# A change to a kernel

A Trainium2 kernel in raw Bass. Each change is traced through the code before it is run; then its result is given, and at the end why.

## The inputs

From the reference program:

~~~python
D_MODEL = 1024
BATCH = 1
SEQ = 1024
DEPTH = 1
D_MIX = D_MODEL
C_CONV = D_MIX // 2
V_HEAD = 64
N_HEADS = (D_MIX - C_CONV) // V_HEAD
QK_NOPE = 64
QK_ROPE = 32
QK_HEAD = QK_NOPE + QK_ROPE
Q_LORA = D_MODEL // 4
KV_LORA = D_MODEL // 8
CONV_K = 31
CONV_PAD = CONV_K // 2
D_FF = 256 * ((8 * D_MODEL // 3 + 255) // 256)
N_MOD = 9
W_IN_COLS = 2 * C_CONV + Q_LORA + KV_LORA + QK_ROPE
ROPE_THETA = 10000.0
Q_BLOCK = 128
EPS = 1e-6
kernel_name = "hybrid_conv_mla_macaron_adaln_encoder"
_drawn_inputs = setup_inputs
def setup_inputs(seed: int = 0) -> dict:
    key = jax.random.key(seed)
    ks = jax.random.split(key, 24)
    def w(k, shape, fan_in):
        return jax.random.normal(k, shape, jnp.float32) * (fan_in ** -0.5)
    def gain(k, shape):
        return 1.0 + 0.01 * jax.random.normal(k, shape, jnp.float32)
    def bias(k, shape):
        return 0.01 * jax.random.normal(k, shape, jnp.float32)
    L = DEPTH
    return {
        "x": jax.random.normal(ks[0], (BATCH, SEQ, D_MODEL), jnp.float32),
        "c": jax.random.normal(ks[1], (BATCH, D_MODEL), jnp.float32),
        "positions": jnp.broadcast_to(jnp.arange(SEQ, dtype=jnp.int32), (BATCH, SEQ)),
        "w_ada": w(ks[2], (L, D_MODEL, N_MOD * D_MODEL), D_MODEL),
        "b_ada": bias(ks[3], (L, N_MOD * D_MODEL)),
        "ffn1_wg": w(ks[4], (L, D_MODEL, D_FF), D_MODEL),
        "ffn1_wu": w(ks[5], (L, D_MODEL, D_FF), D_MODEL),
        "ffn1_wd": w(ks[6], (L, D_FF, D_MODEL), D_FF),
        "w_in": w(ks[7], (L, D_MODEL, W_IN_COLS), D_MODEL),
        "g_q_lat": gain(ks[8], (L, Q_LORA)),
        "g_kv_lat": gain(ks[9], (L, KV_LORA)),
        "w_q_up": w(ks[10], (L, Q_LORA, N_HEADS * QK_HEAD), Q_LORA),
        "w_kv_up": w(ks[11], (L, KV_LORA, N_HEADS * (QK_NOPE + V_HEAD)), KV_LORA),
        "g_q_head": gain(ks[12], (L, QK_HEAD)),
        "g_k_head": gain(ks[13], (L, QK_HEAD)),
        "conv_w": w(ks[14], (L, CONV_K, 1, C_CONV), CONV_K),
        "conv_b": bias(ks[15], (L, C_CONV)),
        "g_conv_ln": gain(ks[16], (L, C_CONV)),
        "b_conv_ln": bias(ks[17], (L, C_CONV)),
        "w_out": w(ks[18], (L, D_MIX, D_MODEL), D_MIX),
        "ffn2_wg": w(ks[19], (L, D_MODEL, D_FF), D_MODEL),
        "ffn2_wu": w(ks[20], (L, D_MODEL, D_FF), D_MODEL),
        "ffn2_wd": w(ks[21], (L, D_FF, D_MODEL), D_FF),
        "g_final": gain(ks[22], (L, D_MODEL)),
    }
def setup_inputs(seed=0):
    import zlib
    import numpy as np
    out = dict(_drawn_inputs(seed))
    spreads = {}
    factors = {'b_ada': 4.855,
     'g_q_lat': 8.0,
     'g_kv_lat': 8.0,
     'g_q_head': 8.0,
     'g_k_head': 8.0,
     'conv_b': 8.0,
     'g_conv_ln': 8.0,
     'b_conv_ln': 8.0,
     'g_final': 5.628}
    for name, (base, spread) in spreads.items():
        noise = np.random.default_rng([zlib.crc32(name.encode()), seed]).standard_normal(out[name].shape)
        drawn = base * np.exp(spread * noise) if base else spread * noise
        out[name] = __import__('jax').numpy.asarray(drawn.astype(out[name].dtype))
    for name, factor in factors.items():
        out[name] = (out[name] * factor).astype(out[name].dtype)
    return out
~~~

## The kernel

This version passes the check below. Parts that the changes do not touch are left out, as marked.

~~~python
from contextlib import ExitStack
import numpy as np
import concourse.bass as bass
from concourse import mybir
from concourse.alu_op_type import AluOpType as ALU
ACT = mybir.ActivationFunctionType
AX_X = mybir.AxisListType.X
F32 = mybir.dt.float32
F32R = mybir.dt.float32r
I32 = mybir.dt.int32
P = 128
HALF = 512
EPS = 1e-6
HI, LO = 0, 1
PASSES = ((HI, HI), (HI, LO), (LO, HI))
def build(nc, A, out):
    D = A["x"].shape[2]
    S = A["x"].shape[1]
# ... lines 19 to 21 left out
    NH = S // HALF
    THALF = NT // NH
# ... lines 24 to 26 left out
    CH = A["conv_b"].shape[1]
    CONV_K = A["conv_w"].shape[1]
    QL, KVL = A["g_q_lat"].shape[1], A["g_kv_lat"].shape[1]
    QK = A["g_q_head"].shape[1]
    NHD = A["w_q_up"].shape[2] // QK
    VH = (D - CH) // NHD
    NOPE = A["w_kv_up"].shape[2] // NHD - VH
    ROPE = QK - NOPE
# ... lines 35 to 50 left out
    with ExitStack() as ctx:
        def sem(name):
            return ctx.enter_context(nc.semaphore(name))
# ... lines 54 to 66 left out
        KB = 1024
        ident = sb("ident", [P, P])
        ones = sb("ones", [P, P])
        CC = CH // P
        V_BADA, V_C = 0, N_MOD * KC
        V_CB = V_C + KC
        V_LG, V_LB = V_CB + CC, V_CB + 2 * CC
        V_GQ, V_GKV = V_CB + 3 * CC, V_CB + 3 * CC + QL // P
        NV = V_GKV + KVL // P
        vect = sb("vect", [P, NV])
        silu_c = sb("silu_c", [P, KC])
        modc = sb("modc", [P, N_MOD * KC])
        stat = sb("stat", [P, 4 * NT])
        zstat = sb("zstat", [P, 6 * NT])
        mhalf = sb("mhalf", [P, 2 * NT])
# ... lines 82 to 88 stand in the diff
            [("ac", [P, CC, ACW], F32), ("wq", [P, 2, QL // P, NHD * QK], F32R), ("kr", [P, NT, ROPE], F32),
             ("cs", [P, NT, ROPE], F32), ("cw", [P, CC, CONV_K + 2], F32), ("grot", [P, 2, ROPE], F32),
             ("rqk", [P, NT, 2 * NHD], F32)],
            [("_ac2", [P, CC, ACW], F32), ("prod", [P, 2, S], F32)])
        xh, xl, ada01, qn, kn, vn, vs, wo = region(
            64 * KB, [("xh", [P, KC, S], F32R), ("xl", [P, KC, S], F32R)],
            [("ada01", [P, 2, KC, D], F32)],
            [("qn", [P, NT, NHD, QK], F32), ("kn", [P, NT, NHD, NOPE], F32), ("vn", [P, NT, NHD, VH], F32),
             ("vs", [P, 2, NT, VA], F32)],
            [("wo", [P, KC, 2, D], F32R)])
        X = (xh, xl)
        W1, _w0, WDL, E0, E1, sq, rt = region(
            32 * KB, [("W1", [P, CPG, 2, 2, KC, P], F32R)],
            [("_w0", [P, 2, 2, KC, P], F32R), ("WDL", [P, CPG, 2, D], F32R)],
            [("E0", [P, NT, HALF], F32), ("E1", [P, NT, HALF], F32)],
            [("sq", [P, 2, NHD * (QK + NOPE)], F32), ("rt", [P, 4, NT, NHD, ROPE // 2], F32),
            ])
        EX = (E0, E1)
        AT, XS, wl, czh, czl, qkT, _x4, mixT = region(
# ... lines 108 to 110 left out
            [("qkT", [P, 2, 2, 2, S], F32R)],
            [("_x4", [P, NT // 2, D], F32), ("mixT", [P, 2, 2, KC, P], F32R)])
        CZ = (czh, czl)
        rawg, rawu, rawd, vec, wqr, _u2, latb, _g3, _u3, wkv, slot, qs, _s2, att, wor = region(
# ... lines 115 to 117 left out
            [("_g3", [P, KC, GW], F32), ("_u3", [P, KC, GW], F32), ("wkv", [P, 2, NHD * 2 * NOPE], F32R)],
            [("slot", [P, 2, NT, QK], F32), ("qs", [P, NT, 2 * NHD], F32), ("_s2", [P, 384], F32), ("att", [P, NT, NHD, VH], F32)],
            [("wor", [P, 2, D], F32)])
        wkr = rawu[:].rearrange("p k n -> p (k n)")[:, 0:NHD * 2 * NOPE]
# ... lines 122 to 129 left out
        tmp = sb("tmp", [P, 2, HALF])
        grow = sb("grow", [P, D])
        ps = ctx.enter_context(nc.psum_tensor("ps", [P, 8, HALF], F32))
# ... lines 133 to 155 left out
        class Norm:
            def __init__(self, before, banks, first_slot=0):
                self.tiles, self.units = before * NT, before * NH * KC
# ... lines 159 to 171 left out
            return g
        ns = [Norm(0, ((2, 3, 4, 5, 6), (4, 5, 6))), Norm(1, ((2, 3, 7), (4, 5, 6)), THALF), Norm(2, ((2, 3, 7), (4, 5, 6)))]
        FINAL = 3 * NT
        fs = [ffn_sems("ffn1"), ffn_sems("ffn2")]
        U = gate_up_sems("glu")
        h_saved, h_back = sem("h_saved"), [sem(f"h_back{n}") for n in range(2)]
        small_in, lat_in = sem("small_in"), [sem("lat_in0"), sem("lat_in1")]
        up_in = [sem("wq_in"), sem("wkv_in")]
        pads, pos_ok, trig_ok, cw_ok = sem("pads"), sem("pos_ok"), sem("trig_ok"), sem("cw_ok")
        wl_hi, wl_lo, lat_mm, z_sq, z_rstd = (sem(n) for n in (
            "wl_hi", "wl_lo", "lat_mm", "z_sq", "z_rstd"))
        z_turned, z_hi, z_lo = sem("z_turned"), sem("z_hi"), sem("z_lo")
        up_scaled, up_hi, up_lo, up_mm, up_out = (sem(n) for n in ("up_scaled", "up_hi", "up_lo", "up_mm", "up_out"))
        qk_sq, qk_sum_t, qk_sum, qk_rstd, rope = (sem(n) for n in ("qk_sq", "qk_sum_t", "qk_sum", "qk_rstd", "rope"))
        grot_in, dve_step, cs_ok, tap0, rot_step = sem("grot_in"), sem("dve_step"), sem("cs_ok"), sem("tap0"), sem("rot_step")
# ... lines 187 to 193 stand in the diff
        ln_mean, ln_mm, ln_act, ln_pool, ln_dve = (sem(n) for n in ("ln_mean", "ln_mm", "ln_act", "ln_pool", "ln_dve"))
        wo_in, wo_scaled, wo_hi, wo_lo = [sem("wo_in0"), sem("wo_in1")], sem("wo_scaled"), sem("wo_hi"), sem("wo_lo")
        mix_hi, mix_lo, mix_mm, mix_added = sem("mix_hi"), sem("mix_lo"), sem("mix_mm"), sem("mix_added")
        gfin_in, o_ok = sem("gfin_in"), sem("o_ok")
        def sp_load_gu(e, f, w, g):
            if not (isinstance(g, int) and g == 0):
                e.wait_ge(f.gu_lo, g * (2 * CPG))
            e.dma_start(rawg[:], w[0][:, :, bass.ds(g * GW, GW)]).then_inc(f.g_in, 16)
            e.dma_start(rawu[:], w[1][:, :, bass.ds(g * GW, GW)]).then_inc(f.u_in, 16)
        def sp_load_d(e, f, w, g):
            if not (isinstance(g, int) and g == 0):
                e.wait_ge(f.d_lo, g * CPG)
            e.dma_start(rawd[:], w[2][:, bass.ds(g * CPG, CPG), :]).then_inc(f.d_in, 16)
        def act_hi_gu(e, f, g, c, gate_free, ms=(0, 1), arrived=None):
            for m in ms:
# ... lines 209 to 212 left out
                e.activation(W1[:, c, m, HI], raw[:, :, c * P:(c + 1) * P], ACT.Copy).then_inc(f.gu_hi, 1)
        def dve_lo_gu(e, f, g, c, m):
            raw = (rawg, rawu)[m]
            e.wait_ge(f.gu_hi, g * (2 * CPG) + (2 * c + m + 1))
            e.tensor_tensor(W1[:, c, m, LO], raw[:, :, c * P:(c + 1) * P], W1[:, c, m, HI].bitcast(F32),
                            ALU.subtract).then_inc(f.gu_lo, 1)
        def dve_scale_d(e, f, g):
            e.wait_ge(f.d_in, g * 16 + 16)
            for c in range(CPG):
                e.scalar_tensor_tensor(out=rawd[:, c], in0=rawd[:, c], scalar=0.5, in1=grow[:], op0=ALU.mult,
                                       op1=ALU.mult).then_inc(f.d_scaled, 1)
        def act_hi_d(e, f, g, wd=WD):
            for c in range(CPG):
                e.wait_ge(f.d_scaled, g * CPG + c + 1)
                e.activation(wd[:, c, HI], rawd[:, c], ACT.Copy).then_inc(f.d_hi, 1)
        def dve_lo_d(e, f, g, wd=WD, cs=range(CPG)):
            for c in cs:
                e.wait_ge(f.d_hi, g * CPG + c + 1)
                e.tensor_tensor(wd[:, c, LO], rawd[:, c], wd[:, c, HI].bitcast(F32), ALU.subtract).then_inc(f.d_lo, 1)
        STEPS = [(0, 0), (0, 1), (1, 0), (1, 1)]
        FIRST_STEPS = [(0, 0), (1, 0), (0, 1), (1, 1)]
        def pe_gateup(e, f, n, g, first=False, after={}, ahead=KC):
            for s, (c, h) in enumerate(FIRST_STEPS if first else STEPS):
                if not (first and s < 2):
                    e.wait_ge(f.mul, g * 4 + s - 1)
                for m in range(2):
                    e.wait_ge(f.gu_lo, g * (2 * CPG) + (2 * c + m + 1))
                    bank = 2 * (s % 2) + m
                    k = 0
                    for kc in range(KC):
                        if first and s % 2 == 0 and m == 0:
                            e.wait_ge(x_lo, n.units + h * KC + kc + 1)
                        for wx, xx in PASSES:
                            mm = e.matmul(ps[:, bank], W1[:, c, m, wx, kc], X[xx][:, kc, h * HALF:(h + 1) * HALF],
                                          start=(k == 0), stop=(k == 3 * KC - 1))
                            k += 1
                        if first and s == 0 and m == 0 and ahead + kc < KC:
                            pe_turn_unit(e, n, ahead + kc)
                        place = m * KC + kc
                        if first and s == 1 and place % 3 < 2 and place < 3 * KC // 2:
# ... lines 253 to 256 left out
        def act_silu(e, f, n, g, s):
# ... lines 258 to 260 left out
            else:
                e.wait_ge(x_lo, n.units + NH * KC)
            e.activation(tmp[:, s % 2], ps[:, 2 * (s % 2)], ACT.Silu).then_inc(f.silu, 1)
        def dve_hidden(e, f, g, par, s, steps=STEPS):
            c, h = steps[s]
            tok = slice(h * HALF, (h + 1) * HALF)
            e.wait_ge(f.silu, g * 4 + s + 1)
            e.tensor_tensor(tmp[:, s % 2], ps[:, 2 * (s % 2) + 1], tmp[:, s % 2], ALU.mult).then_inc(f.mul, 1)
            e.wait_ge(f.mul, g * 4 + s + 1)
            e.tensor_copy(AT[:, par, c, HI, tok], tmp[:, s % 2]).then_inc(f.a_hi, 1)
            e.wait_ge(f.a_hi, g * 4 + s + 1)
            e.tensor_tensor(AT[:, par, c, LO, tok], tmp[:, s % 2], AT[:, par, c, HI, tok].bitcast(F32),
                            ALU.subtract).then_inc(f.a_lo, 1)
        DB = 3
        def pe_down(e, f, g, par, ks, wd=WD):
            for k in ks:
# ... lines 277 to 285 left out
                for c in range(CPG):
                    for wx, ax in PASSES:
                        mm = e.matmul(ps[:, 4 + k % DB], AT[:, par, c, ax, t * P:(t + 1) * P],
                                      wd[:, c, wx, h * HALF:(h + 1) * HALF], start=(n == 0), stop=(n == 3 * CPG - 1))
                        n += 1
                mm.then_inc(f.down_mm, 1)
        def dve_add(e, f, g, ks):
            for k in ks:
                t, h = divmod(k, 2)
                e.wait_ge(f.down_mm, g * (2 * NT) + k + 1)
                dst = H[:, t, h * HALF:(h + 1) * HALF]
# ... lines 297 to 303 left out
        def act_scale_row(e, n, t):
            e.wait_ge(rms_inv, n.tiles + t + 1)
            e.activation(XS[:, n.slot(t)], H[:, t], ACT.Copy, scale=stat[:, 2 * NT + t:2 * NT + t + 1]).then_inc(scaled, 1)
        def act_norm(e, n, shift, scale, ready, before_unit, before_rows):
# ... lines 308 to 313 left out
            for u in range(KC):
                before_unit(u)
                act_modulate(e, n, shift, scale, u)
# ... lines 317 to 322 left out
            for u in range(KC, 2 * KC):
                act_modulate(e, n, shift, scale, u)
        def pool_rstd(e, base):
            for t in range(NT):
                e.wait_ge(sumsq, base + t + 1)
                e.tensor_scalar(stat[:, NT + t:NT + t + 1], stat[:, t:t + 1], 1.0 / D, EPS, ALU.mult, ALU.add)\
# ... lines 329 to 343 left out
        def act_modulate(e, n, shift, scale, u):
# ... lines 345 to 348 left out
            e.activation(tmp[:, u % 2], ps[:, n.banks[h][kc % len(n.banks[h])]], ACT.Identity,
                         bias=modc[:, shift * KC + kc:shift * KC + kc + 1],
                         scale=modc[:, scale * KC + kc:scale * KC + kc + 1]).then_inc(modulated, 1)
        def dve_cut_x(e, n, units):
            for u in units:
                h, kc = divmod(u, KC)
                tok = slice(h * HALF, (h + 1) * HALF)
                e.wait_ge(modulated, n.units + u + 1)
                e.tensor_copy(xh[:, kc, tok], tmp[:, u % 2]).then_inc(x_hi, 1)
                e.wait_ge(x_hi, n.units + u + 1)
                e.tensor_tensor(xl[:, kc, tok], tmp[:, u % 2], xh[:, kc, tok].bitcast(F32), ALU.subtract)\
# ... lines 360 to 365 left out
        def dve_ada_piece(e, v, kc, src=None):
# ... lines 367 to 369 left out
            if kc == 0:
# ... lines 371 to 376 left out
                e.tensor_scalar(ada_acc[:], src, silu_c[:, kc:kc + 1], None, ALU.mult).then_inc(ada_step, 1)
            else:
                e.wait_ge(ada_step, v * KC + kc)
                e.scalar_tensor_tensor(out=ada_acc[:], in0=src, scalar=silu_c[:, kc:kc + 1], in1=ada_acc[:],
                                       op0=ALU.mult, op1=ALU.add).then_inc(ada_step, 1)
# ... lines 382 to 388 left out
        def dve_ada_column(e, v):
            e.wait_ge(acc_used, v + 1)
            cols = slice(v * KC, (v + 1) * KC)
# ... lines 392 to 396 left out
        def pe_ada_half(e, v, h):
# ... lines 398 to 403 left out
            e.matmul(ps[:, MISC], ones[:], ada_acc[:, h * HALF:(h + 1) * HALF], start=True, stop=True).then_inc(acc_used, 1)
        def dve_ada_half(e, v, h):
            e.wait_ge(acc_used, v * 2 + (h - 1))
            part = ada_acc[:, h * HALF:(h + 1) * HALF].rearrange("p (k j) -> p k j", j=P)
            e.tensor_tensor(part, ps[:, MISC].rearrange("p (k j) -> p k j", j=P),
                            ident[:].unsqueeze(1).broadcast_to([P, KC // 2, P]), ALU.mult).then_inc(col_half, 1)
# ... lines 410 to 415 left out
        def dve_gate1_row(e, h):
            e.wait_ge(acc_used, 2 * G1 + h - 1)
            half = grow[:, h * HALF:(h + 1) * HALF]
            e.tensor_tensor(half, ps[:, MISC], half, ALU.add).then_inc(col_half, 1)
        def dve_row_diag(e, v, row=grow):
            e.tensor_tensor(row[:].rearrange("p (k j) -> p k j", k=KC), ident[:].unsqueeze(1).broadcast_to([P, KC, P]),
                            modc[:, v * KC:(v + 1) * KC].unsqueeze(2).broadcast_to([P, KC, P]), ALU.mult).then_inc(row_src, 1)
        ROW_BANKS = (MISC, 4)
        def pe_row(e, r, row=grow):
            e.wait_ge(row_src, r + 1)
            for h in range(2):
                mm = e.matmul(ps[:, ROW_BANKS[h]], ones[:], row[:, h * HALF:(h + 1) * HALF], start=True, stop=True)
            mm.then_inc(row_mm, 1)
        def dve_row_copy(e, r, row=grow):
            e.wait_ge(row_mm, r + 1)
            for h in range(2):
                e.tensor_copy(row[:, h * HALF:(h + 1) * HALF], ps[:, ROW_BANKS[h]]).then_inc(row_ok, 1)
# ... lines 433 to 442 left out
        def sp_ffn(e, f, w, ada):
            def turn(i, last):
                for j in (1, 2):
                    g = i * 2 + j
                    if not (last and j == 2):
# ... lines 448 to 452 left out
        def act_ffn(e, f, n):
            def period(g, first, last):
                if not first:
# ... lines 456 to 458 left out
                if not last and not first:
                    act_hi_gu(e, f, g + 1, 0, g * 4 + 2)
                act_silu(e, f, n, g, 2)
                if first:
                    act_hi_gu(e, f, g + 1, 0, g * 4 + 3)
                act_silu(e, f, n, g, 3)
                if last:
# ... lines 466 to 469 left out
            def turn(i, last):
                period(i * 2 + 1, False, False)
                period(i * 2 + 2, False, last)
            run_turns(e, turn)
        def dve_period(e, f, g, par, last, pieces, made):
# ... lines 475 to 482 left out
            if not last:
# ... lines 484 to 488 left out
            if last:
# ... lines 490 to 494 left out
            for c in range(CPG):
                dve_add(e, f, g - 1, range(4 * c, 4 * c + 4))
                if last:
# ... lines 498 to 531 left out
        def dve_turns(e, f, ada):
            def turn(i, last):
                for j, par in ((1, 1), (2, 0)):
                    dve_period(e, f, i * 2 + j, par, last and j == 2, ada_pieces(i, j) if ada else [],
                               vector_made(i, j) if ada else None)
            run_turns(e, turn)
        def pe_turns(e, f, n, ada):
            def turn(i, last):
# ... lines 540 to 549 left out
        NU = 2 * NH
        TURNS = NHD // 2
        AUG = QK + 1
        def at(i, m):
            return (i + m // NU, m % NU)
        def pe_max(e, i, m, p, start=False):
            i, m = at(i, m)
            hp, h = divmod(m, NH)
            t = h * THALF + p
            if p == 0:
                e.wait_ge(qk_lo, i * 8 + (hp * 4 + 3 + h))
            if not start:
                e.wait_ge(s_max, i * 16 + (m * 4 + p))
            elif p >= 2:
                e.wait_ge(s_max, p - 1)
            for b in range(NH):
                mm = e.matmul(ps[:, b + (2 * (p % 2) if start else 0)], qkT[0:QK, hp, 0, HI, t * P:(t + 1) * P],
                              qkT[0:QK, hp, 1, HI, b * HALF:(b + 1) * HALF], start=True, stop=True)
            mm.then_inc(max_mm, 1)
        def dve_max(e, i, m, p, start=False):
            i, m = at(i, m)
            e.wait_ge(max_mm, i * 16 + (m * 4 + p + 1))
            b = 2 * (p % 2) if start else 0
            e.tensor_reduce(negmax[:, m % 2, p:p + 1], ps[:, b:b + NH].rearrange("p b k -> p (b k)"), AX_X, ALU.max,
                            negate=True).then_inc(s_max, 1)
        def pe_max_row(e, i, m, first=False):
            i, m = at(i, m)
            e.wait_ge(s_max, i * 16 + (m * 4 + 4))
# ... lines 578 to 584 stand in the diff
                mm = e.matmul(ps[0:1, MISC, p * P:(p + 1) * P], negmax[:, m % 2, p:p + 1], ident[:], start=True, stop=True)
            mm.then_inc(m_row, 1)
        def max_place(m, a):
            hp, h = divmod(m, NH)
            return qkT[QK:AUG, hp, 0, a, h * HALF:(h + 1) * HALF]
        def act_max_hi(e, i, m):
            i, m = at(i, m)
            e.wait_ge(m_row, i * 4 + (m + 1))
            e.activation(max_place(m, HI), ps[0:1, MISC], ACT.Copy).then_inc(m_hi, 1)
        def dve_max_lo(e, i, m):
            i, m = at(i, m)
            e.wait_ge(m_hi, i * 4 + (m + 1))
            e.tensor_tensor(max_place(m, LO), ps[0:1, MISC], max_place(m, HI).bitcast(F32), ALU.subtract).then_inc(m_lo, 1)
        def pe_scores(e, i, m, p):
            hp, h = divmod(m, NH)
# ... lines 600 to 603 left out
            for b in range(2):
                kt = 2 * p + b
                for k, (x, y) in enumerate(PASSES):
                    mm = e.matmul(ps[:, 2 + 2 * (p % 2) + b], qkT[0:AUG, hp, 1, x, kt * P:(kt + 1) * P],
                                  qkT[0:AUG, hp, 0, y, h * HALF:(h + 1) * HALF], start=(k == 0), stop=(k == 2))
# ... lines 609 to 615 left out
        def pe_pv(e, i, m, p):
            hp = (m - 1) % NU // NH
            if p == 0:
                e.wait_ge(s_exp, i * 16 + m * 4)
                if m % NH == 1:
                    e.wait_ge(v_ok, i * 2 + (hp + 1))
                if not (isinstance(i, int) and i == 0 and m == 1):
                    e.wait_ge(pv_out, i * 4 + (m - 1))
            for kt in range(NT):
                mm = e.matmul(ps[:, 6, p * VA:(p + 1) * VA], EX[(m - 1) % 2][:, kt, p * P:(p + 1) * P], vs[:, hp, kt],
# ... lines 626 to 628 left out
        def dve_pv_out(e, i, m):
            hp, h = (m - 1) % NU // NH, (m - 1) % NH
            chunk = i if m >= 1 else i - 1
            got = ps[:, 6, 0:THALF * VA].rearrange("p (t d) -> p t d", t=THALF)
            rec = grow[:, 0:THALF].unsqueeze(2)
            e.wait_ge(pv_mm, i * 4 + m)
            e.reciprocal(rec, got[:, :, VH:VH + 1]).then_inc(pv_rec, 1)
            e.wait_ge(pv_rec, i * 4 + m)
            dst = att[:, h * THALF:(h + 1) * THALF, bass.ds(chunk * 2 + hp, 1), :].rearrange("p t a d -> p t (a d)")
            e.tensor_tensor(dst, got[:, :, 0:VH], rec.broadcast_to([P, THALF, VH]), ALU.mult).then_inc(pv_out, 1)
        def act_v(e, i, hp, first=False):
            hd = i * 2 + hp
            if not first:
                e.wait_ge(pv_mm, hd * 2 - 2)
            e.activation(vs[:, hp, :, 0:VH], vn[:, :, bass.ds(hd, 1), :].rearrange("p t a d -> p t (a d)"), ACT.Copy)\
                .then_inc(v_ok, 1)
        FIRST_HEAD = (0, 2, 1, 3)
        FIRST_BANKS = (3, 2, MISC, 6)
        def head_unit(n, first):
            return (FIRST_HEAD[n], FIRST_BANKS[n]) if first else (n, MISC)
        def pe_turn_head(e, i, hp, n, first=False):
            u, bank = head_unit(n, first)
            if first:
# ... lines 652 to 679 stand in the diff
            e.wait_ge(qk_rstd, count)
            return r
        def pool_slot_k(e, hd, tiles, r):
            n = tiles.stop - tiles.start
            e.tensor_tensor(slot[:, 1, tiles, 0:NOPE], kn[:, tiles, bass.ds(hd, 1), :].rearrange("p t a d -> p t (a d)"),
                            r.broadcast_to([P, n, NOPE]), ALU.mult)
            return e.tensor_tensor(slot[:, 1, tiles, NOPE:QK], kr[:, tiles], r.broadcast_to([P, n, ROPE]), ALU.mult)
        def pool_slot_q(e, hd, tiles, r):
            n = tiles.stop - tiles.start
            return e.tensor_tensor(slot[:, 0, tiles], qn[:, tiles, bass.ds(hd, 1), :].rearrange("p t a d -> p t (a d)"),
                                   r.broadcast_to([P, n, QK]), ALU.mult)
        def pool_first_slots(e):
            for h in range(NH):
                tiles = slice(h * THALF, (h + 1) * THALF)
                e.wait_ge(qk_sum, h + 1)
                e.tensor_scalar(qs[:, tiles], qs[:, tiles], 1.0 / QK, EPS, ALU.mult, ALU.add).then_inc(qk_rstd, 1)
# ... lines 696 to 699 left out
        def pool_slots(e, i, hp):
            hd = i * 2 + hp
            tiles = slice(0, NT)
            count = hd * 2 + (3 * NH - 2)
            r = pool_inv_rms(e, hd, 1, tiles, count + 1)
            e.wait_ge(qk_turned, 3 if isinstance(hd, int) and hd == 1 else hd * 4 - 2)
            pool_slot_k(e, hd, tiles, r).then_inc(slot_k, 1)
            r = pool_inv_rms(e, hd, 0, tiles, count + 2)
            e.wait_ge(qk_turned, hd * 4)
            pool_slot_q(e, hd, tiles, r).then_inc(slot_q, 1)
        CT = TURNS - 1
        TT = (CONV_K - 1) // CT
        PRODUCTS = ((2, 1, 2, 1), (0, 1, 2, 1))
        def products(m, p0, p1):
            start = m // NH * TT + m % NH * sum(PRODUCTS[0])
            return range(start + sum(PRODUCTS[m % NH][:p0]), start + sum(PRODUCTS[m % NH][:p1]))
        def act_prod(e, i, n, first):
            c, k = 2 + n % 2, 1 + n // 2
            if not (first and n < 2):
                e.wait_ge(conv_add, i * (2 * TT) + (n - 1))
            e.activation(prod[:, n % 2], ac[:, c, bass.ds(i * TT + k, S)], ACT.Copy,
                         scale=cw[:, c, bass.ds(i * TT + k, 1)]).then_inc(prod_ok, 1)
        def pool_conv(e, i, n, first):
            c = 2 + n % 2
            e.wait_ge(prod_ok, i * (2 * TT) + (n + 1))
            if not (first and n < 2):
# ... lines 726 to 729 left out
        def dve_tap(e, i, chunks=(0, 1)):
            for c in chunks:
                e.wait_ge(conv, i * 2 + (c - 1))
                e.scalar_tensor_tensor(out=cv[:, c], in0=ac[:, c, bass.ds(i, S)], scalar=cw[:, c, bass.ds(i, 1)],
                                       in1=cv[:, c], op0=ALU.mult, op1=ALU.add).then_inc(conv, 1)
        def dve_conv(e, a, b):
            with e.Fori(a, b) as i:
                dve_tap(e, i)
        def dve_tap0(e, c, count):
            e.tensor_scalar(cv[:, c], ac[:, c, 0:S], cw[:, c, 0:1], vect[:, V_CB + c:V_CB + c + 1], ALU.mult, ALU.add)\
                .then_inc(count, 1)
        squares = (prod[:, 0], prod[:, 1], pp[:, 0], pp[:, 1])
        def pool_pair_sums(e, pairs, done):
            for n, (dst, a, b) in enumerate(pairs):
                if n == 2:
                    e.wait_ge(ln_pool, done + 2)
                e.tensor_tensor(dst, a, b, ALU.add).then_inc(ln_pool, 1)
        def pe_ln_mean(e, h):
# ... lines 748 to 754 stand in the diff
        def dve_ln_mean(e, h):
            e.wait_ge(ln_mm, h + 1)
            for c in range(CC):
                x = cv[:, c, h * HALF:(h + 1) * HALF]
                e.scalar_tensor_tensor(out=x, in0=ps[:, MISC], scalar=-1.0 / CH, in1=x, op0=ALU.mult, op1=ALU.add)\
                    .then_inc(ln_mean, 1)
        def act_ln_square(e, c):
            e.wait_ge(ln_mean, 2 * CC)
            e.activation(squares[c], cv[:, c], ACT.Square).then_inc(ln_act, 1)
        def pe_ln_var(e):
            e.wait_ge(ln_pool, 6)
            e.wait_ge(m_lo, NU * TURNS)
            for t in range(NT):
                mm = e.matmul(ps[:, MISC, t:t + 1], pp[:, 0, t * P:(t + 1) * P], ones[:, 0:1], start=True, stop=True)
            mm.then_inc(ln_mm, 1)
        def dve_ln_var(e):
            e.wait_ge(ln_mm, 3)
            e.tensor_scalar(stat[:, 0:NT], ps[:, MISC, 0:NT], 1.0 / CH, 1e-5, ALU.mult, ALU.add).then_inc(ln_dve, 1)
        def dve_ln_diag(e):
            e.wait_ge(ln_pool, 7)
            e.tensor_tensor(pp[:, 1].rearrange("p (k j) -> p k j", k=NT), ident[:].unsqueeze(1).broadcast_to([P, NT, P]),
                            stat[:, NT:2 * NT].unsqueeze(2).broadcast_to([P, NT, P]), ALU.mult).then_inc(ln_dve, 1)
        def pe_ln_rstd(e):
            e.wait_ge(ln_dve, 2)
            e.wait_ge(s_max, 4 * NU * TURNS)
            for h in range(2):
                mm = e.matmul(ps[:, h], ones[:], pp[:, 1, h * HALF:(h + 1) * HALF], start=True, stop=True)
            mm.then_inc(ln_mm, 1)
        def dve_ln_scale(e):
            e.wait_ge(ln_mm, 4)
            for c in range(CC):
                e.tensor_tensor(cv[:, c], cv[:, c], ps[:, 0:2].rearrange("p b n -> p (b n)"), ALU.mult).then_inc(ln_dve, 1)
        def act_ln_swish(e):
            for c in range(CC):
                e.wait_ge(ln_dve, 3 + c)
                e.activation(cv[:, c], cv[:, c], ACT.Silu, bias=vect[:, V_LB + c:V_LB + c + 1],
                             scale=vect[:, V_LG + c:V_LG + c + 1]).then_inc(ln_act, 1)
        WO_AT = {(1, 3): 0, (2, 0): 1, (2, 2): 2, (2, 3): 3, (3, 0): 4, (3, 1): 5, (3, 2): 6}
        def pool_wo_scale(e, c):
            e.wait_ge(wo_in[c % 2], 16 * (c // 2 + 1))
            e.tensor_tensor(wor[:, c % 2], wor[:, c % 2], gm_row[:], ALU.mult).then_inc(wo_scaled, 1)
        def act_wo_hi(e, c):
            e.wait_ge(wo_scaled, c + 1)
            if c == 0:
                e.wait_ge(slot_k, NHD + 1)
            if c == 5:
                e.wait_ge(v_ok, NHD)
            if c == 7:
                e.wait_ge(pv_mm, 2 * NHD)
            e.activation(wo[:, c, HI], wor[:, c % 2], ACT.Copy).then_inc(wo_hi, 1)
        def dve_wo_lo(e, c):
            e.wait_ge(wo_hi, c + 1)
            e.tensor_tensor(wo[:, c, LO], wor[:, c % 2], wo[:, c, HI].bitcast(F32), ALU.subtract).then_inc(wo_lo, 1)
        def run_units(e, unit):
            for m in range(NU):
                unit(0, m, True, False)
            with e.Fori(1, TURNS - 1) as i:
                for m in range(NU):
                    unit(i, m, False, False)
            for m in range(NU):
                unit(TURNS - 1, m, False, True)
        def next_head(i, m):
            return (i, 1) if m // NH == 0 else (i + 1, 0)
# ... lines 818 to 826 left out
        def _(e):
# ... lines 828 to 833 left out
            for m, g in enumerate(("g_q_head", "g_k_head")):
                e.dma_start(gains[0:NOPE, m:m + 1], A[g][:, 0:NOPE].rearrange("a d -> d a")).then_inc(vec_in, 16)
# ... lines 836 to 841 left out
            for v in range(2):
                for k in range(KC // 2):
                    two = slice(2 * k, 2 * k + 2)
# ... lines 845 to 872 left out
            for m, g in enumerate(("g_q_head", "g_k_head")):
                e.dma_start(grot[:, m], A[g][:, NOPE:QK].broadcast_to([P, ROPE])).then_inc(grot_in, 16)
            e.wait_ge(U.gu_lo, 2 * 2 * CPG)
            e.dma_start(wqr[:, :, 0:NHD * QK], A["w_q_up"][0].rearrange("(k p) n -> p k n", p=P)).then_inc(up_in[0], 16)
            e.dma_start(wkr, A["w_kv_up"][0]).then_inc(up_in[1], 16)
            e.wait_ge(qk_turned, 4 * NHD)
# ... lines 879 to 883 left out
            for n in range(2):
                half = slice(n * THALF, (n + 1) * THALF)
# ... lines 886 to 901 left out
        def _(e):
            e.memset(gains[:], 1.0)
# ... lines 904 to 921 left out
            e.tensor_scalar(zstat[:, 2 * NT:3 * NT], zstat[:, 0:NT], 1.0 / QL, EPS, ALU.mult, ALU.add)
            e.tensor_scalar(zstat[:, 3 * NT:4 * NT], zstat[:, NT:2 * NT], 1.0 / KVL, EPS, ALU.mult, ALU.add)\
# ... lines 924 to 929 left out
            def unit(i, m, first, last):
                if m % NH == 1 and not last:
                    pool_slots(e, i + 1, m // NH)
                if not last:
                    for n in products(m, 0, THALF):
                        pool_conv(e, i, n, first)
# ... lines 936 to 953 left out
        def _(e):
# ... lines 955 to 975 left out
            def sigmoid(s):
# ... lines 977 to 979 left out
                else:
                    e.wait_ge(x_lo, n.units + NH * KC)
                e.activation(tmp[:, s % 2], ps[:, 2 * (s % 2)], ACT.Sigmoid).then_inc(U.silu, 1)
            for b in range(2):
                sigmoid(b)
                e.wait_ge(lat_in[b], 16)
                e.activation(wl[:, HI, :, b * NZ:(b + 1) * NZ], (lata, latb)[b][:], ACT.Copy).then_inc(wl_hi, 1)
# ... lines 987 to 993 left out
            for t in range(NT):
# ... lines 995 to 999 left out
                e.activation(zz[:, t], b[:, 0:QL + KVL], ACT.Copy)
                e.activation(kr[:, t], b[:, QL + KVL:W_IN_L], ACT.Copy)
                if t >= 1:
                    e.wait_ge(z_sq, 2 * t)
                e.activation(tmp[:, 0, 0:QL], b[:, 0:QL], ACT.Square, accum_out=zstat[:, t:t + 1]).then_inc(z_sq, 1)
                e.activation(tmp[:, 1, 0:KVL], b[:, QL:QL + KVL], ACT.Square, accum_out=zstat[:, NT + t:NT + t + 1])\
# ... lines 1006 to 1008 left out
            for v in range(6):
                e.wait_ge(z_turned, v + 1)
                c, h = divmod(v, 2)
                e.activation(CZ[HI][:, c, h * HALF:(h + 1) * HALF], ps[:, 4 + v % 3], ACT.Copy).then_inc(z_hi, 1)
            sigmoid(5)
            e.wait_ge(up_scaled, QL // P)
            e.activation(wq[:, HI], wqr[:, :, 0:NHD * QK], ACT.Copy).then_inc(up_hi, 1)
            e.wait_ge(up_scaled, QL // P + 1)
            e.activation(wkv[:, HI], wkr, ACT.Copy).then_inc(up_hi, 1)
# ... lines 1018 to 1021 left out
            for t in range(NT):
                e.wait_ge(up_mm, t + 1)
                b = 4 * (t % 2)
                e.activation(qn[:, t].rearrange("p (b h) d -> p b (h d)", b=2), ps[:, b:b + 2, 0:NHD // 2 * QK], ACT.Copy,
                             scale=zstat[:, 4 * NT + t:4 * NT + t + 1]).then_inc(up_out, 1)
                kv = ps[:, b + 2:b + 4].rearrange("p b (h d) -> p (b h) d", d=NOPE + VH)
                e.activation(kn[:, t], kv[:, :, 0:NOPE], ACT.Copy, scale=zstat[:, 5 * NT + t:5 * NT + t + 1])
                e.activation(vn[:, t], kv[:, :, NOPE:NOPE + VH], ACT.Copy, scale=zstat[:, 5 * NT + t:5 * NT + t + 1])\
# ... lines 1030 to 1034 left out
                e.activation(sl[:, 0:NHD * QK], qn[:, t].rearrange("p h d -> p (h d)"), ACT.Square).then_inc(qk_sq, 1)
                e.activation(sl[:, NHD * QK:NHD * (QK + NOPE)], kn[:, t].rearrange("p h d -> p (h d)"), ACT.Square)\
# ... lines 1037 to 1041 left out
            def unit(i, m, first, last):
                for p in range(THALF):
                    if m % NH == 0 and not (last and m // NH == 1):
                        act_head_unit(e, *next_head(i, m), p)
                    if p == 3 and not (last and m == NU - 1):
                        act_max_hi(e, i, m + 1)
                    if last and m == 2 and p < 2:
                        act_ln_square(e, 2 * p)
                        act_ln_square(e, 2 * p + 1)
                    if p == 3 and m % NH == 1 and not (last and m // NH == 1):
                        act_v(e, *next_head(i, m), first=first and m == 1)
                    act_exp(e, i, m, p)
                    if last and (m, p) in WO_AT:
                        act_wo_hi(e, WO_AT[m, p])
                    if not last:
                        for n in products(m, p, p + 1):
                            act_prod(e, i, n, first)
# ... lines 1059 to 1075 left out
        def _(e):
# ... lines 1077 to 1080 left out
            e.tensor_scalar(gains[0:QK, 0:1], gains[0:QK, 0:1], float(QK) ** -0.5, None, ALU.mult).then_inc(vec_ok, 1)
# ... lines 1082 to 1123 left out
            def glu(s):
# ... lines 1125 to 1128 left out
                e.tensor_tensor(ac[:, 2 * g + c, CONV_PAD + h * HALF:CONV_PAD + (h + 1) * HALF],
                                ps[:, 2 * (s % 2) + 1], tmp[:, s % 2], ALU.mult).then_inc(U.mul, 1)
            for b in range(2):
                glu(b)
                e.wait_ge(wl_hi, b + 1)
                part = slice(b * NZ, (b + 1) * NZ)
                e.tensor_tensor(wl[:, LO, :, part], (lata, latb)[b][:], wl[:, HI, :, part].bitcast(F32), ALU.subtract)\
# ... lines 1136 to 1143 left out
            link(e.tensor_tensor(trig[:, 0], posc[:].unsqueeze(2).broadcast_to([P, NT, ROPE]),
                                 trig[:, 2, 0:1].broadcast_to([P, NT, ROPE]), ALU.mult))
            for h in range(2):
                part = slice(h * RH, (h + 1) * RH)
                e.tensor_scalar(trig[:, 1, :, part], trig[:, 0, :, part], 1.0 / (2 * np.pi), (0.25, 0.0)[h], ALU.mult, ALU.add)\
# ... lines 1149 to 1151 left out
            link(e.tensor_scalar(trig[:, 1], trig[:, 1], ROUND, ROUND, ALU.add, ALU.subtract))
            for part in TWO_PI:
                link(e.scalar_tensor_tensor(out=trig[:, 0], in0=trig[:, 1], scalar=-part, in1=trig[:, 0], op0=ALU.mult,
# ... lines 1155 to 1170 left out
            for v in range(6):
                e.wait_ge(z_hi, v + 1)
                c, h = divmod(v, 2)
                tok = slice(h * HALF, (h + 1) * HALF)
                e.tensor_tensor(CZ[LO][:, c, tok], ps[:, 4 + v % 3], CZ[HI][:, c, tok].bitcast(F32), ALU.subtract)\
# ... lines 1176 to 1178 left out
            for c in range(QL // P):
                w = wqr[:, c, 0:NHD * QK]
                e.tensor_scalar(w, w, vect[:, V_GQ + c:V_GQ + c + 1], None, ALU.mult).then_inc(up_scaled, 1)
            e.wait_ge(up_in[1], 16)
            e.tensor_scalar(wkr, wkr, vect[:, V_GKV:V_GKV + 1], None, ALU.mult).then_inc(up_scaled, 1)
            glu(5)
            e.wait_ge(up_hi, 1)
            e.tensor_tensor(wq[:, LO], wqr[:, :, 0:NHD * QK], wq[:, HI].bitcast(F32), ALU.subtract).then_inc(up_lo, 1)
            e.wait_ge(up_hi, 2)
            e.tensor_tensor(wkv[:, LO], wkr, wkv[:, HI].bitcast(F32), ALU.subtract).then_inc(up_lo, 1)
# ... lines 1189 to 1193 left out
            e.memset(vs[:, :, :, VH:VA], 1.0).then_inc(k_ones, 1)
# ... lines 1195 to 1200 left out
            link(e.tensor_tensor(k2, kr[:], kr[:], ALU.mult))
            e.tensor_reduce(krs, k2, AX_X, ALU.add)
            e.wait_ge(grot_in, 32)
            link(e.tensor_tensor(kr[:], kr[:], grot[:, 1:2].broadcast_to([P, NT, ROPE]), ALU.mult))
# ... lines 1205 to 1207 left out
            for to, a, b in ((part[0], x1, cos), (part[1], x2, sin), (part[2], x2, cos), (part[3], x1, sin)):
                link(e.tensor_tensor(to, a, b, ALU.mult))
            link(e.tensor_tensor(x1, part[0], part[1], ALU.subtract))
            e.tensor_tensor(x2, part[2], part[3], ALU.add).then_inc(rope, 1)
            def rotate_q(t, stage):
                rot = qn[:, t, :, NOPE:QK]
                pair = rot.rearrange("p h (s d) -> p h s d", s=2)
                by = [c[:, t:t + 1].unsqueeze(2).broadcast_to([P, NHD, 2, RH]) for c in (cos, sin)]
                to = [rt[:, 2 * n:2 * n + 2, t].rearrange("p s h d -> p h s d") for n in range(2)]
                if stage == 0:
                    e.tensor_tensor(rot, rot, grot[:, 0:1].broadcast_to([P, NHD, ROPE]), ALU.mult).then_inc(rot_step, 1)
                elif stage == 1:
                    e.wait_ge(rot_step, 3 * t + 1)
                    for n in range(2):
                        e.tensor_tensor(to[n], pair, by[n], ALU.mult).then_inc(rot_step, 1)
                else:
                    e.wait_ge(rot_step, 3 * t + 3)
                    e.tensor_tensor(pair[:, :, 0], to[0][:, :, 0], to[1][:, :, 1], ALU.subtract)
                    e.tensor_tensor(pair[:, :, 1], to[0][:, :, 1], to[1][:, :, 0], ALU.add).then_inc(rope, 1)
            for t in range(NT):
# ... lines 1228 to 1230 left out
                e.tensor_reduce(qs[:, t, 0:NHD], sl[:, 0:NHD * QK].rearrange("p (h d) -> p h d", d=QK), AX_X, ALU.add)
                rotate_q(t, 1)
                e.wait_ge(qk_sq, 2 * t + 2)
                e.tensor_reduce(qs[:, t, NHD:2 * NHD], sl[:, NHD * QK:NHD * (QK + NOPE)].rearrange("p (h d) -> p h d", d=NOPE),
                                AX_X, ALU.add).then_inc(qk_sum_t, 1)
                rotate_q(t, 2)
                if t % THALF == THALF - 1:
                    tiles = slice(t + 1 - THALF, t + 1)
                    e.wait_ge(qk_sum_t, t + 1)
                    e.tensor_tensor(qs[:, tiles, NHD:2 * NHD], qs[:, tiles, NHD:2 * NHD],
                                    krs[:, tiles].unsqueeze(2).broadcast_to([P, THALF, NHD]), ALU.add).then_inc(qk_sum, 1)
            for u in range(2):
                dve_head_unit(e, 0, 0, u, True)
            e.tensor_copy(qkT[QK:AUG, :, 1, HI], ones[QK:AUG, 0:1].unsqueeze(2).broadcast_to([1, 2, S])).then_inc(k_ones, 1)
            e.tensor_scalar(qkT[QK:AUG, :, 1, LO], ones[QK:AUG, 0:1].unsqueeze(2).broadcast_to([1, 2, S]), 0.0, None,
                            ALU.mult).then_inc(k_ones, 1)
            e.wait_ge(rope, 1 + NT)
            for u in range(2, 4):
                dve_head_unit(e, 0, 0, u, True)
            for p in range(THALF):
                dve_max(e, 0, 0, p, True)
            dve_max_lo(e, 0, 0)
            def unit(i, m, first, last):
                for p in range(THALF):
                    if not (last and m == NU - 1):
                        dve_max(e, i, m + 1, p)
                    if p == 3 and not (last and m == NU - 1):
                        dve_max_lo(e, i, m + 1)
                    if m % NH == 0:
                        if not (last and m // NH == 1):
                            dve_head_unit(e, *next_head(i, m), p)
                    elif not last:
                        dve_tap(e, i * DTT + (DT + m // NH * 2 + p // 2), (p % 2,))
                    if p == 0 and not (first and m < 2):
                        dve_pv_out(e, *at(i, m - 1))
                    if last and m == 1 and p in (1, 2):
                        dve_ln_mean(e, p - 1)
                    if last and m == 3 and p == 1:
                        dve_ln_var(e)
                    if last and (m, p) in WO_AT:
                        dve_wo_lo(e, WO_AT[m, p])
                    if last and m == 3 and p == 2:
                        dve_ln_diag(e)
            run_units(e, unit)
            def cut_mix(t, part):
                if t == 0 and part == 0:
                    e.wait_ge(ln_act, 2 * CC)
                    e.wait_ge(s_mm, 4 * NU * TURNS)
                if part == 1:
                    e.wait_ge(att_turned, t + 1)
                if t >= 2:
                    e.wait_ge(mix_mm, 2 * t - 2)
                dst = mixT[:, t % 2, HI, part * CC:(part + 1) * CC]
                e.tensor_copy(dst, mix_src(part, t)).then_inc(mix_hi, 1)
                e.wait_ge(mix_hi, cut_place(t, part))
                dst = mixT[:, t % 2, LO, part * CC:(part + 1) * CC]
                e.tensor_tensor(dst, mix_src(part, t), mixT[:, t % 2, HI, part * CC:(part + 1) * CC].bitcast(F32),
                                ALU.subtract).then_inc(mix_lo, 1)
# ... lines 1289 to 1296 left out
            for t in range(NT):
# ... lines 1298 to 1300 left out
                for h in range(2):
                    e.wait_ge(mix_mm, 2 * t + h + 1)
                    e.wait_ge(h_back[t // THALF], 16)
                    dst = H[:, t, h * HALF:(h + 1) * HALF]
# ... lines 1305 to 1316 left out
            def final(t):
                e.wait_ge(rms_inv, FINAL + t + 1)
                e.scalar_tensor_tensor(out=H[:, t], in0=H[:, t], scalar=stat[:, 2 * NT + t:2 * NT + t + 1], in1=grow[:],
                                       op0=ALU.mult, op1=ALU.mult).then_inc(o_ok, 1)
# ... lines 1321 to 1327 left out
        def _(e):
# ... lines 1329 to 1341 left out
            pe_gateup(e, f, n, 0, first=True, after={3: gate1_row}, ahead=AHEAD)
# ... lines 1343 to 1356 left out
            pe_gateup(e, U, n, 0, first=True, after={2: small_turns})
# ... lines 1358 to 1383 left out
            for t in range(NT):
# ... lines 1385 to 1389 left out
                tok = slice(t * P, (t + 1) * P)
                for h in range(2):
                    k = 0
                    for c in range(QL // P):
                        for wx, xx in PASSES:
                            e.matmul(ps[:, b + h, 0:NHD // 2 * QK], CZ[xx][:, c, tok],
                                     wq[:, wx, c, h * (NHD // 2 * QK):(h + 1) * (NHD // 2 * QK)], start=(k == 0),
                                     stop=(k == 3 * (QL // P) - 1))
                            k += 1
                for h in range(2):
                    for k, (wx, xx) in enumerate(PASSES):
                        mm = e.matmul(ps[:, b + 2 + h], CZ[xx][:, QL // P, tok], wkv[:, wx, h * HALF:(h + 1) * HALF],
# ... lines 1402 to 1413 left out
            def unit(i, m, first, last):
                for p in range(THALF):
                    if m % NH == 0 and not (last and m // NH == 1):
                        pe_turn_head(e, *next_head(i, m), p)
                    if not (last and m == NU - 1):
                        pe_max(e, i, m + 1, p)
                    pe_scores(e, i, m, p)
                    if p == THALF - 1 and not (last and m == NU - 1):
                        pe_max_row(e, i, m + 1)
                    if last and m == 1 and p in (1, 2):
                        pe_ln_mean(e, p - 1)
                    if last and m == 3 and p == 1:
                        pe_ln_var(e)
                    if not (first and m == 0):
# ... lines 1428 to 1432 left out
            def pe_turn_att(t):
                if t < 2:
                    e.wait_ge(pv_out, NU * TURNS)
# ... lines 1436 to 1442 left out
            def pe_mix(m, part):
                t, h = divmod(m, 2)
                if part == 0:
                    if m >= MB:
                        e.wait_ge(mix_added, m - MB + 1)
                    elif m == 2:
                        e.wait_ge(pv_out, NU * TURNS)
                if h == 0:
                    e.wait_ge(mix_lo, cut_place(t, part))
                for c in range(part * CC, (part + 1) * CC):
                    if m == 0 and c in (0, KC - 1):
                        e.wait_ge(wo_lo, KC - 1 if c == 0 else KC)
                    for k, (wx, xx) in enumerate(PASSES):
                        mm = e.matmul(ps[:, 4 + m % MB], mixT[:, t % 2, xx, c], wo[:, c, wx, h * HALF:(h + 1) * HALF],
# ... lines 1457 to 1476 left out
            pe_gateup(e, f, n, 0, first=True, after={3: lambda: pe_row(e, 1)}, ahead=5)
# ... lines 1478 to 1482 left out
def kernel(**inputs):
# ... lines 1484 to 1487 left out
    for name in _INS:
        a = np.ascontiguousarray(inputs[name])
        arrays[f"in_{name}"] = a
        A[name] = nc.dram_tensor(f"in_{name}", a.shape, mybir.dt.from_np(a.dtype), kind="ExternalInput").ap()
# ... lines 1492 to 1495 left out
~~~

## The check

Each version is built for the chip and then run in the instruction-level simulator with its race detector on. The run must end, and the outputs must be finite and agree with the reference within bounds. A version can fail by a data race, a semaphore race, a deadlock, NaN or inf, wrong values, a read of memory that it has not written, or a refusal by the build. The simulator fills memory that was never written with NaN and refuses most reads of bytes that still belong to an earlier tile.

## Change 1, to the kernel above

~~~diff
--- before.py
+++ after.py
@@ -82,7 +82,7 @@
         gains = sb("gains", [P, 2])
         negmax = sb("negmax", [P, 2, THALF])
         NZ = W_IN_L // 2
-        VA = VH + 2
+        VA = 2 * VH
         ACW = S + CONV_K + 1
         H, ac, wq, kr, cs, cw, grot, rqk, _ac2, prod = region(
             32 * KB, [("H", [P, NT, D], F32)],
@@ -187,7 +187,7 @@
         conv = sem("conv")
         prod_ok, conv_add = sem("prod_ok"), sem("conv_add")
         slot_q, slot_k, k_ones = sem("slot_q"), sem("slot_k"), sem("k_ones")
-        qk_turned, qk_y, qk_hi, qk_lo = sem("qk_turned"), sem("qk_y"), sem("qk_hi"), sem("qk_lo")
+        qk_turned, qk_hi, qk_lo = sem("qk_turned"), sem("qk_hi"), sem("qk_lo")
         max_mm, s_max, m_row, m_hi, m_lo = (sem(n) for n in ("max_mm", "s_max", "m_row", "m_hi", "m_lo"))
         s_mm, s_exp, pv_mm, pv_rec, pv_out = (sem(n) for n in ("s_mm", "s_exp", "pv_mm", "pv_rec", "pv_out"))
         v_ok, att_turned = sem("v_ok"), sem("att_turned")
@@ -578,7 +578,7 @@
             if not first:
                 e.wait_ge(m_lo, i * 4 + m)
             ahead = m % NH == 1 and not (isinstance(i, int) and i == TURNS - 1 and m // NH == 1)
-            e.wait_ge(qk_y, i * 8 + (4 * (m // NH) + (8 if ahead else 4)))
+            e.wait_ge(qk_lo, i * 8 + (4 * (m // NH) + (8 if ahead else 4)))
             if isinstance(i, int) and (i, m) == (TURNS - 1, 2):
                 e.wait_ge(ln_mean, 2 * CC)
             for p in range(THALF):
@@ -652,28 +652,27 @@
                 e.wait_ge((slot_k, slot_q)[u // 2], u % 2 + 1)
             else:
                 e.wait_ge((slot_k, slot_q)[u // 2], i * 2 + (hp + 2))
-                e.wait_ge(qk_y, i * 8 + (hp * 4 + n))
+                e.wait_ge(qk_lo, i * 8 + (hp * 4 + n))
                 if n == 0:
                     e.wait_ge(m_lo, i * 4 + (hp * 2 - 1))
             for k in range(THALF):
                 mm = e.transpose(ps[0:QK, bank, k * P:(k + 1) * P], slot[:, 1 - u // 2, (u % 2) * THALF + k], ident[:])
             mm.then_inc(qk_turned, 1)
+        def head_place(hp, u):
+            return hp, 1 - u // 2, slice((u % 2) * HALF, (u % 2 + 1) * HALF)
         def act_head_unit(e, i, hp, n, first=False):
             u, bank = head_unit(n, first)
+            hp_, m, tok = head_place(hp, u)
             e.wait_ge(qk_turned, i * 8 + (hp * 4 + n + 1))
-            if not (first and n < 2):
-                e.wait_ge(qk_lo, i * 8 + (hp * 4 + n - 1))
-            m = 1 - u // 2
-            e.activation(tmp[0:QK, n % 2], ps[0:QK, bank], ACT.Copy, scale=gains[0:QK, m:m + 1]).then_inc(qk_y, 1)
+            e.activation(qkT[0:QK, hp_, m, HI, tok], ps[0:QK, bank], ACT.Copy, scale=gains[0:QK, m:m + 1])\
+                .then_inc(qk_hi, 1)
         def dve_head_unit(e, i, hp, n, first=False):
-            u, _bank = head_unit(n, first)
-            qk, h = 1 - u // 2, u % 2
-            tok = slice(h * HALF, (h + 1) * HALF)
-            e.wait_ge(qk_y, i * 8 + (hp * 4 + n + 1))
-            e.tensor_copy(qkT[0:QK, hp, qk, HI, tok], tmp[0:QK, n % 2]).then_inc(qk_hi, 1)
+            u, bank = head_unit(n, first)
+            hp_, m, tok = head_place(hp, u)
             e.wait_ge(qk_hi, i * 8 + (hp * 4 + n + 1))
-            e.tensor_tensor(qkT[0:QK, hp, qk, LO, tok], tmp[0:QK, n % 2], qkT[0:QK, hp, qk, HI, tok].bitcast(F32),
-                            ALU.subtract).then_inc(qk_lo, 1)
+            e.scalar_tensor_tensor(out=qkT[0:QK, hp_, m, LO, tok], in0=ps[0:QK, bank], scalar=gains[0:QK, m:m + 1],
+                                   in1=qkT[0:QK, hp_, m, HI, tok].bitcast(F32), op0=ALU.mult, op1=ALU.subtract)\
+                .then_inc(qk_lo, 1)
         def pool_inv_rms(e, hd, m, tiles, count):
             r, ms = (x[:, tiles].rearrange("p t (m h) -> p t m h", m=2)[:, :, m, bass.ds(hd, 1)] for x in (rqk, qs))
             e.tensor_tensor(r, ms, mhalf[:, tiles].unsqueeze(2), ALU.pow).then_inc(qk_rstd, 1)
@@ -748,7 +747,7 @@
             if h == 0:
                 e.wait_ge(ln_pool, 3)
                 e.wait_ge(m_lo, NU * (TURNS - 1) + 2)
-                e.wait_ge(qk_y, 4 * NHD)
+                e.wait_ge(qk_lo, 4 * NHD)
             else:
                 e.wait_ge(ln_mean, CC)
             e.matmul(ps[:, MISC], ones[:], pp[:, 0, h * HALF:(h + 1) * HALF], start=True, stop=True).then_inc(ln_mm, 1)
~~~

### Trace

1. The diff, in order:
   - `VA = VH + 2` becomes `2 * VH`: width of `vs` and of the slices of `ps[:, 6]`.
   - Semaphore `qk_y` is removed.
   - `pe_max_row`: its wait on `qk_y` moves to `qk_lo` with the same count.
   - `pe_turn_head`: its wait on `qk_y` moves to `qk_lo`, same count.
   - `head_place` is new. `act_head_unit` writes `qkT[..., HI]` straight from PSUM and increments `qk_hi`; `tmp` is no longer used there.
   - `dve_head_unit` makes `LO` in one `scalar_tensor_tensor` from PSUM, `gains` and `HI`.
   - `pe_ln_mean`: `qk_y` becomes `qk_lo`, 4*NHD.

2. Space for `VA = 128`. NT = 8 and NHD = 8. The 64 KiB region holds `qn` 8\*8\*96\*4 = 24576, `kn` 16384, `vn` 16384 and `vs` 2\*8\*128\*4 = 8192 bytes. The sum is 65536, exactly 64\*1024, so it fits. In PSUM, THALF\*VA = 4\*128 = 512 floats, exactly bank 6.

3. Does the wider `vs` reach bytes that someone else still uses?
   - It spans 56 to 64 KiB. `wo` chunk 7 has the same span, and `act_wo_hi` at c == 7 waits for `pv_mm` 2\*NHD = 16, the last PV group.
   - Under the earlier layout the span is `xl` kc 6 and 7. The old `vs` (4224 bytes) already covered kc 6 for both token halves, and kc 7 is read in the same accumulation chains as kc 6. The waits before the memset are in omitted lines 1189 to 1193.
   - `e.memset(vs[:, :, :, VH:VA], 1.0)` fills all 64 extra columns, and `act_v` fills 0:VH, so every column is written. Nothing fails here.

4. New operands. `act_head_unit` reads `ps[0:QK, bank]` and writes SBUF F32R with a [96,1] scale. `dve_head_unit` has one tensor input in PSUM and one in SBUF, and a pointer scalar in SBUF, all starting at partition 0. The Trainium skill's PSUM page allows VectorE at most one tensor input from PSUM, and that holds here. The value is ps\*gain - HI, the same residual as before.

5. Do ACT and DVE collide on the bank? DVE waits `qk_hi` ≥ i\*8 + hp\*4 + n + 1, which ACT raises when its read of that bank completes. PE rewrites MISC in the next `pe_turn_head` after `qk_lo` ≥ i\*8 + hp\*4 + n, so after DVE's read. In the first head the banks are 3, 2, MISC and 6. `pe_max` at p = 0 waits `qk_lo` ≥ 3 before start-mode p = 1 writes banks 2 and 3, and `pe_max_row(0, 0)` waits for 4, which covers bank 6 and MISC. These orders close.

6. Is `HI` overwritten while PE still reads it? ACT writes hp = 1 in unit (i, 0) after that unit's `qk_turned`. The transposes come on the PE queue after unit (i-1, 3), whose scores were hp = 1's last readers. The TensorE page says matmuls start and complete in program order, so `qk_turned` covers them. Row QK:AUG is partition 96, outside 0:QK. No race there.

7. The moved waits now need DVE instead of ACT, so each needs a cycle test. In `pe_turn_head` for unit (0, 0), head (0, 1), p = 1 waits `qk_lo` ≥ 0 + 4 + 1 = 5. DVE reaches that unit after `dve_max(0, 1, 0)`, whose matmul PE issued in p = 0, and ACT's head unit 0 precedes its `act_exp` 0. No cycle: `qk_lo` reaches 5, and likewise 6 at p = 1 and 7 at p = 2.

8. `pe_max_row` in the same unit, at p = 3: PE runs `pe_turn_head(0, 1, 3)`, `pe_max(0, 1, 3)`, `pe_scores(0, 0, 3)`, then `pe_max_row(e, 0, 1)`. Inside, m = 1, so `ahead = m % NH == 1 and not (...)` is true, as i = 0 is not TURNS - 1 = 3. The wait is `qk_lo` ≥ 0\*8 + (4\*0 + 8) = 8.

9. Who brings `qk_lo` to 8? The printed increments are in `dve_head_unit` only: four in the first head (1 to 4), then one for each p of unit (0, 0) (5 to 8). The eighth is `dve_head_unit(0, 1, 3)`. The DVE `unit` at p = 3, m = 0 reads:
   - `dve_max(e, i, m + 1, p)`
   - `if p == 3 and not (...): dve_max_lo(e, i, m + 1)`
   - `if m % NH == 0: ... dve_head_unit(e, *next_head(i, m), p)`

   So `dve_max_lo(0, 1)` stands ahead of the eighth increment on DVE's queue, and this order is not touched by the diff.

10. What does `dve_max_lo(0, 1)` wait for? `e.wait_ge(m_hi, i * 4 + (m + 1))` is `m_hi` ≥ 2. The second `m_hi` comes from `act_max_hi(0, 1)`, which waits `m_row` ≥ 2. The second `m_row` is the increment at the end of `pe_max_row(0, 1)`, after its matmuls. Those stand behind the wait for `qk_lo` ≥ 8.

11. The question is whether anything breaks the ring. With `qk_y` the eighth count came from ACT, whose unit runs `act_head_unit` before `act_max_hi`, so PE could go on while DVE sat in `dve_max_lo`. With `qk_lo` the ring is PE (`qk_lo` 8) → DVE (`m_hi` 2) → ACT (`m_row` 2) → PE. ACT completes its head unit 3 and raises `qk_hi` to 8, but DVE is held one instruction earlier with `qk_lo` at 7. VectorE's queue is strict FIFO by the skill, so the later instruction cannot overtake. The ring closes on every schedule.

12. Remaining place: `pe_ln_mean` waits `qk_lo` ≥ 4\*8 = 32 in the last turn at m = 1. The last head's units are made in unit (3, 0), so that wait could be met if it were reached.

13. Weighing: space, operand rules, bank sharing and the overwriting of `HI` all hold. The certain fault is the ring in unit (0, 0) at p = 3, met in the first attention turn before any output is stored. The forecast is that PE, DVE and ACT stop for ever with `qk_lo` = 7, `m_row` = 1 and `m_hi` = 1.

Verdict before the run: it deadlocks (chance of passing: 3 in 100).

### Result

The version deadlocked.

~~~text
DeadlockException: Deadlock detected!
simulate(): machine quiescent with 45 timeline(s) still parked — deadlock:
  core 0 I-1552: parked on SemWait { wait: SyncWait { sync_type: semaphore, id: 225, ant_name: Some("m_row"), wait_mode: sem_ge_imm, wait_value: Some(2), wait_reg: None }, receive_overhead_ns: 8 }
  core 0 I-318: parked on SemWait { wait: SyncWait { sync_type: semaphore, id: 220, ant_name: Some("qk_turned"), wait_mode: sem_ge_imm, wait_value: Some(32), wait_reg: None }, receive_overhead_ns: 0 }
  core 0 I-3886: parked on SemWait { wait: SyncWait { sync_type: semaphore, id: 226, ant_name: Some("m_hi"), wait_mode: sem_ge_imm, wait_value: Some(2), wait_reg: None }, receive_overhead_ns: 7 }
[cut]
~~~

## Trying a fix

Steps 9 to 11 found this ring. I-1552, parked on `m_row` 2, fits `act_max_hi(0, 1)`; I-3886, parked on `m_hi` 2, fits `dve_max_lo(0, 1)`. PE's `qk_lo` 8 line falls in the cut part. VectorE must finish head unit 3 before `dve_max_lo`.

~~~diff
--- before.py
+++ after.py
@@ -1254,6 +1254,4 @@
                     if not (last and m == NU - 1):
                         dve_max(e, i, m + 1, p)
-                    if p == 3 and not (last and m == NU - 1):
-                        dve_max_lo(e, i, m + 1)
                     if m % NH == 0:
                         if not (last and m // NH == 1):
@@ -1261,4 +1259,6 @@
                     elif not last:
                         dve_tap(e, i * DTT + (DT + m // NH * 2 + p // 2), (p % 2,))
+                    if p == 3 and not (last and m == NU - 1):
+                        dve_max_lo(e, i, m + 1)
                     if p == 0 and not (first and m < 2):
                         dve_pv_out(e, *at(i, m - 1))
~~~

Head unit 3 needs only `qk_hi` 8, which ACT raises before `act_max_hi`, so `qk_lo` reaches 8 and PE can overwrite MISC safely. Unit (i, 2) is cured by the same order. Counts and space stay; `dve_tap` waits only on `conv`, whose printed increments are VectorE's own. The remaining risk is a later fault hidden by the stop, perhaps around the wider `vs` in left-out lines. Chance of passing: 88 in 100.

The patched version passed the check.

The run confirms that the reordered queue ends and gives right values in the simulator; the patched version was not run on a chip. It cures the ring and keeps the whole change. It gives up `dve_max_lo` ahead of `dve_head_unit`, and in odd units ahead of `dve_tap`, where no ring called for it. No other printed place needs mending.

## Why change 1 failed

The deciding rule is in-order issue: a wait is never met if its increment is queued behind another wait that depends on it. It comes from the code's queue order and the Trainium skill's VectorE queue, strict FIFO. In the passing kernel ACT raised the eighth `qk_y` in `act_head_unit`, ahead of `act_max_hi`, so the same DVE order was harmless. A chip would hang too (not run).

The trace in hindsight. The forecast was right, by the real cause. Steps 8 to 11 decided it and hold when recounted.

Neither `qk_lo` = 7 nor PE's parked wait for 8 is printed; both rest on the code. Step 3 left the waits before the `vs` memset to omitted lines, and step 2 used NT = 8 from one. The first `m_row` and `m_hi` increments also rest on omitted start code. The patched version keeps `VA = 2 * VH` and the bank sharing, so its pass supports closing those in the simulator only.

To carry over. When a wait is moved from one engine's semaphore to a later engine's, list what that later engine has queued ahead of the needed increment, and check whether any of it waits, directly or through other engines, on the instruction that now waits.
